# A change to a kernel

A Trainium2 kernel in raw Bass. Each change is traced through the code before it is run; then its result is given, and at the end why.

## The inputs

From the reference program:

~~~python
D_MODEL = 1024
BATCH = 1
SEQ = 256
DEPTH = 1
DEC_BATCH = 8
DEC_SEQ = 8
PAST_LEN = 2048
PAGE_SIZE = 128
MIX_WIDTH = D_MODEL
POOL_WIDTH = MIX_WIDTH // 2
POOL_WINDOWS = (2, 4, 8, 16)
POOL_GROUPS = len(POOL_WINDOWS)
POOL_GROUP_DIM = POOL_WIDTH // POOL_GROUPS
POOL_MAX = max(POOL_WINDOWS)
DN_WIDTH = MIX_WIDTH - POOL_WIDTH
DN_HEAD_DIM = 128
DN_HEADS = DN_WIDTH // DN_HEAD_DIM
CONV_W = 4
DN_CHUNK = 64
IN_WIDTH = POOL_WIDTH + 4 * DN_WIDTH + 2 * DN_HEADS
N_EXPERTS = 32
TOP_K = 4
D_FF = D_MODEL
SWIGLU_LIMIT = 7.0
SWIGLU_ALPHA = 1.702
MOE_BLOCK = 128
PLE_DIM = 256
NORM_EPS = 1e-6
kernel_name = "hybrid_pool_gdn_moe_ple_step"
~~~

The reference program's inputs, by name, type and shape:

~~~text
x_prompt: float32 [1, 256, 1024]
x_sample: float32 [8, 8, 1024]
state_pool: float32 [1, 8, 15, 512]
state_conv: float32 [1, 8, 3, 1536]
state_ssm: float32 [1, 8, 4, 128, 128]
p_prompt: float32 [1, 1, 256, 256]
p_sample: float32 [1, 8, 8, 256]
ln_mix: float32 [1, 1024]
w_in: float32 [1, 1024, 2568]
pool_w: float32 [1, 4, 128, 128]
pool_scale: float32 [1, 512]
conv_w: float32 [1, 4, 1536]
a_log: float32 [1, 4]
dt_bias: float32 [1, 4]
dn_norm: float32 [1, 128]
w_out: float32 [1, 1024, 1024]
ln_moe: float32 [1, 1024]
router_w: float32 [1, 1024, 32]
router_b: float32 [1, 32]
w_gate: float32 [1, 32, 1024, 1024]
b_gate: float32 [1, 32, 1024]
w_up: float32 [1, 32, 1024, 1024]
b_up: float32 [1, 32, 1024]
w_down: float32 [1, 32, 1024, 1024]
b_down: float32 [1, 32, 1024]
ln_ple: float32 [1, 1024]
w_ple_gate: float32 [1, 1024, 1024]
w_ple: float32 [1, 256, 1024]
final_norm: float32 [1024]
~~~

## The kernel

This version passes the check below. Parts that the changes do not touch are left out, as marked.

~~~python
from contextlib import ExitStack
import concourse.bass as bass
from concourse import mybir
F32 = mybir.dt.float32
I32 = mybir.dt.int32
BF16 = mybir.dt.bfloat16
ALU = mybir.AluOpType
ACT = mybir.ActivationFunctionType
AX_X = mybir.AxisListType.X
P = 128
D_MODEL = 1024
KT = D_MODEL // P
SEQ = 256
DB, DS = 8, 8
NSAMP = DB * DS
T = SEQ + NSAMP
TILES = [(0, P), (P, P), (SEQ, NSAMP)]
NT = len(TILES)
POOL_W = 512
WINDOWS = (2, 4, 8, 16)
PG = len(WINDOWS)
PH = max(WINDOWS) - 1
HEADS = 4
CONV = 4
CH = CONV - 1
QKV_T = 3 * HEADS
IN_W = POOL_W + 4 * HEADS * P + 2 * HEADS
NB_IN = 5
E = 32
# ... lines 30 to 41 left out
RING = 8
SLOT = 4096
CPM = 4
RPP = 4
# ... lines 46 to 48 left out
UEW = (PH + SEQ) + DB * (PH + DS)
QEW = (CH + SEQ) + DB * (CH + DS)
LEVELS = 7
OV_MAX = (T * TOPK - 1) // CAP
WIDE = 96
# ... lines 54 to 59 stand in the diff
NORMED = [4, 5, 6, 7, 0, 1, 2, 3]
# ... lines 61 to 71 left out
    def step(ins, s=None, value=None):
        s = own if s is None else s
        counts[s.name] = counts.get(s.name, 0) + 1
        ins.then_inc(s, 1)
        eng.wait_ge(s, counts[s.name] if value is None else value)
    return step
def trunk_kernel(nc, d, o):
    with ExitStack() as ctx:
        def sb(name, shape, dt=F32):
            return ctx.enter_context(nc.sbuf_tensor(name, shape, dt))
        def sem(name):
            return ctx.enter_context(nc.semaphore(name))
        ring = sb("ring", [P, RING, SLOT])
        X = sb("x_resid", [P, NT * D_MODEL])
        H = sb("h_region", [P, QKV_T * T])
        HT = sb("ht_region", [P, KT * T])
        Q = sb("q_region", [P, QKV_T * QEW])
        U = sb("u_region", [P, PG * UEW])
        Z = sb("z_region", [P, 2 * D_MODEL])
        ident = sb("ident", [P, P])
# ... lines 92 to 94 left out
        seg = sb("seg", [NSAMP, NSAMP])
# ... lines 96 to 101 left out
        wrout = sb("wrout", [P, KT, E])
# ... lines 103 to 106 left out
        ov_e = sb("ov_e", [P, OV_MAX], I32)
# ... lines 108 to 119 stand in the diff
        onesab = sb("onesab", [P, 2, 32])
        tok = sb("tok", [P, 3, NT, 8])
        ptmp = sb("ptmp", [P, UEW])
        iti = ptmp[:, 0:P].bitcast(I32)
        PS = ctx.enter_context(nc.psum_tensor("ps", [P, 8, 512], F32))
# ... lines 125 to 127 left out
        hT = HT[:, :].rearrange("p (k t) -> p k t", k=KT)
# ... lines 129 to 147 left out
        gc = sm(30, NT, HEADS)
        egc = sm(42, NT, HEADS)
        kdec = sm(54, NT, HEADS)
# ... lines 151 to 156 left out
        oss = sm(150, 4)
        ssb = sm(148, 1)
        sqb = [X[:, i * T:(i + 1) * T] for i in range(HEADS)]
        bat = X[:, 0:T]
        nkq = X[:, HEADS * T:HEADS * T + T]
        poolw = ring[:, 5, 0:512].rearrange("p (g d) -> p g d", g=PG)
        clast = ring[:, 5, 512:512 + QKV_T * DB * CH]
        ulast = ring[:, 5, 800:800 + PG * NSAMP]
# ... lines 165 to 170 stand in the diff
        corners = [slice(0, 64), slice(64, P)]
# ... lines 172 to 181 left out
        scratch = [quads(X[:, :], P), quads(ring[:, 0, :], P), quads(hmid[:, :].bitcast(F32), NSAMP)]
        hq = [hmid[:, :].bitcast(F32)[:, i * 256:(i + 1) * 256].rearrange("p (h t) -> p h t", h=HEADS) for i in range(6)]
        u_over = [scratch[0][0], scratch[1][0], hq[3]]
        p_over = [scratch[0][5], scratch[1][5], hq[5]]
        sqo = [scratch[0][0], scratch[1][2], scratch[1][0][0:NSAMP]]
# ... lines 187 to 193 stand in the diff
              ring[0:NSAMP, 0, 3072:3584].rearrange("p (h d) -> p h d", h=HEADS)]
        qS2 = ring[0:NSAMP, 0, 3584:4096].rearrange("p (h d) -> p h d", h=HEADS)
# ... lines 196 to 201 left out
        outrow = ring[:, 6, :]
# ... lines 203 to 230 left out
        rs = hmid[:, :].bitcast(F32)
# ... lines 232 to 237 stand in the diff
        cnt = rs[:, 608:640]
# ... lines 239 to 316 left out
        kq_rows = sem("kq_rows")
# ... lines 318 to 321 left out
        g_step = sem("g_step")
# ... lines 323 to 335 stand in the diff
        g_ready = sem("g_ready")
# ... lines 337 to 342 stand in the diff
        ssm_stored = sem("ssm_stored")
        hist_stored = sem("hist_stored")
# ... lines 345 to 363 left out
        uses, fills = {}, [0] * 8
# ... lines 365 to 368 left out
        def nxt(name, banks=range(8)):
            banks = list(banks)
            use(name, banks[rr[0] % len(banks)])
            rr[0] += 1
        for n in (["vecA"] + [f"hT{t}{hf}" for t in range(NT) for hf in range(2)]
                  + ["pr8", "vec", "sc", "sp", "pr9", "ba", "pr10", "pr11", "bar", "pr4", "pr5", "pr6", "pr7",
                     "pr12", "nkq", "pr13", "pr14", "pr15", "gcs", "pr0", "egs", "tok", "pr1", "pr2", "pr3"]
# ... lines 376 to 403 stand in the diff
        for n, b in (("pT0", 0), ("pT1", 1), ("pp00", 2), ("pp10", 3), ("pp20", 4), ("pp01", 5), ("pp11", 1)):
# ... lines 405 to 413 left out
        def bank(name):
            return PS[:, uses[name][0], :]
# ... lines 416 to 423 left out
        def is_filled(eng, name):
            b, k = uses[name]
            eng.wait_ge(filled[b], k + 1)
        def is_drained(eng, name):
            b, k = uses[name]
            eng.wait_ge(drained[b], k + 1)
        def fsem(name):
            return filled[uses[name][0]]
        def dsem(name):
            return drained[uses[name][0]]
# ... lines 434 to 457 left out
        def _(sp):
# ... lines 459 to 496 left out
            sp.dma_start(wrout[:, :, :], d["router_w"][0].rearrange("(k p) e -> p k e", p=P)).then_inc(wrout_in, 16)
# ... lines 498 to 504 stand in the diff
                    load_half(sp, RING + 1, (0, 1), 0, chunk_in[RING + 1])
# ... lines 506 to 511 stand in the diff
                    for q in range(2):
# ... lines 513 to 522 stand in the diff
# ... lines 523 to 632 left out
        def _(pool):
# ... lines 634 to 675 left out
            for part in range(3):
                rows = slice(part * E, (part + 1) * E)
                step(g.tensor_copy(ident3[rows, :], ident[rows, part * E:part * E + EPAD]))
            step(g.memset(rank[:, E:EPAD, :], -1.0))
# ... lines 680 to 692 stand in the diff
# ... lines 693 to 703 left out
            for c in range(PG):
# ... lines 705 to 707 left out
                for k in range(c + 1):
# ... lines 709 to 711 left out
                    step(g.tensor_tensor(dst[:, off:UEW], src[:, off:UEW], src[:, 0:UEW - off], ALU.add),
# ... lines 713 to 724 stand in the diff
        def _(act):
            step = chain(act, a_step)
            a = nc.scalar
            def copy(out, in_, name):
                is_filled(act, name)
                step(a.activation(out, in_, ACT.Copy), dsem(name), uses[name][1] + 1)
# ... lines 731 to 750 left out
                step(ins, dsem("sp") if c == PG - 1 else None, uses["sp"][1] + 1)
# ... lines 752 to 799 left out
            step(a.activation(egs[:, :, :], bank("egs")[:, 0:HEADS * DB].rearrange("p (h b) -> p h b", h=HEADS),
                              ACT.Exp), dsem("egs"), uses["egs"][1] + 1)
            silu_conv(11)
            evacuate(1)
            act.wait_ge(v_mark, VM["tok"])
            step(a.activation(rinv, norms[:, :, 0::2], ACT.Sqrt), a_mark, AM["rinv"])
# ... lines 806 to 822 stand in the diff
                for h in range(HEADS):
                    last = h == HEADS - 1
# ... lines 825 to 845 stand in the diff
                step(a.activation(hT[:, g, :], bank(nm)[:, 0:T], ACT.Copy, scale=vec("pool_scale", g)), dsem(nm), uses[nm][1] + 1)
# ... lines 847 to 887 left out
# ... lines 888 to 893 stand in the diff
            copy(hT[:, 0:4, P:SEQ], bank("rT10").rearrange("p (k t) -> p k t", k=4), "rT10")
# ... lines 895 to 1047 left out
        def _(pe):
            mm = nc.tensor.matmul
            seen = [0] * 8
            def fill(name):
                b, k = uses[name]
                assert k == seen[b], (name, k, seen[b])
                seen[b] += 1
                can_fill(pe, name)
                return PS[:, b, :]
            def tr(out, in_):
                n = in_.shape[0]
                return nc.tensor.transpose(out, in_, ident[0:n, 0:n])
# ... lines 1060 to 1077 left out
                last.then_inc(fsem("sp"), 1)
# ... lines 1079 to 1100 left out
            def gate_inputs():
# ... lines 1102 to 1104 left out
                for k in range(KT):
                    c0 = 32 * (k % 4)
                    last = mm(ps[c0:c0 + 32, 0:T], wtail[:, k, :], hT[:, k, :], start=False, stop=(k >= 4),
                              tile_position=(0, c0), skip_group_check=True)
                last.then_inc(fsem("ba"), 1)
# ... lines 1110 to 1114 left out
            def sums(ps, half):
                for h in range(HEADS):
# ... lines 1117 to 1134 stand in the diff
                    pe.nop().then_inc(win_used, 1)
# ... lines 1136 to 1153 left out
            sums(nps, 1).then_inc(fsem("nkq"), 1)
# ... lines 1155 to 1159 left out
            last.then_inc(fsem("gcs"), 1)
# ... lines 1161 to 1180 left out
            def blocks(t):
                return list(zip(corners, crossed))[0:2 if t < 2 else 1]
            def key_turns(prefix, c0):
                for u, (u0, m) in enumerate(TILES):
                    ps = fill(f"{prefix}{u}")
                    for h in range(HEADS):
                        last = tr(ps[0:m, h * P:(h + 1) * P], ct[:, c0 + h, u0:u0 + m])
                    last.then_inc(fsem(f"{prefix}{u}"), 1)
# ... lines 1189 to 1211 stand in the diff
                ps = fill(f"kqs{r}")
                for h in range(HEADS):
                    for j in range(4):
# ... lines 1215 to 1227 stand in the diff
                ps = fill(f"pm{g}")
                mm(ps[:, 0:SEQ], poolw[:, g, :], prompt_cols(ue, g, PH), start=True, stop=True)
                mm(ps[:, SEQ:T], poolw[:, g, :], sample_cols(ue, g, PH), start=True, stop=True
                   ).then_inc(fsem(f"pm{g}"), 1)
            def block_products(s, t):
# ... lines 1233 to 1235 left out
                for h in range(HEADS):
# ... lines 1237 to 1241 left out
                    if h == HEADS - 1:
                        if psq is not None:
                            last_q.then_inc(fsem(q), 1)
# ... lines 1245 to 1252 stand in the diff
                    if s == LEVELS - 1 and t == 1:
                        pool_product(3)
                    if s == 1:
                        is_drained(pe, f"T{t}")
# ... lines 1257 to 1266 left out
                    for h in range(HEADS):
# ... lines 1268 to 1273 stand in the diff
                    is_drained(pe, f"P{s}{t}")
                    if s == LEVELS - 1:
# ... lines 1276 to 1278 left out
                                      start=True, stop=True)
# ... lines 1280 to 1285 stand in the diff
                ps = fill(f"oT{t}")
# ... lines 1287 to 1299 stand in the diff
                if n == P:
# ... lines 1301 to 1329 left out
            def logits(t, ks=range(KT)):
                t0, n = TILES[t]
                ps = bank(f"lg{t}") if ks[0] else fill(f"lg{t}")
                for k in ks:
# ... lines 1334 to 1339 stand in the diff
                for k in ks:
                    last = mm(ps[:, 0:256], hT[:, k, P:SEQ], wo[k][:, c0:c0 + 256], start=(k == 0), stop=(k == KT - 1))
                if KT - 1 in ks:
                    last.then_inc(fsem(name), 1)
# ... lines 1344 to 1349 stand in the diff
            is_drained(pe, "QT22")
# ... lines 1351 to 1374 left out
            projection_part(0, 0, range(4, 8), ps_a)
# ... lines 1376 to 1387 stand in the diff
            is_drained(pe, "oT1")
            projection_part(1, 0, range(8), fill("op10"))
# ... lines 1390 to 1402 stand in the diff
# ... lines 1403 to 1420 left out
            mm(ps[:, E:2 * E], strictb[:, :], selb[:, 2, :], start=False, stop=True).then_inc(fsem("rkA"), 1)
# ... lines 1422 to 1549 left out
                                                 **({"tile_position": (0, s0_)} if width < CAP else {}))
# ... lines 1551 to 1731 left out
        def _(dve):
# ... lines 1733 to 1735 left out
            def mark(ins, name):
                marked[0] += 1
                assert VM[name] == marked[0], (name, VM[name], marked[0])
                ins.then_inc(v_mark, 1)
                dve.wait_ge(v_mark, marked[0])
            def drain(ins, name):
                step(ins, dsem(name), uses[name][1] + 1)
            def over(ap, h, m):
                n = ap.shape[0]
                return ap.unsqueeze(2).broadcast_to([n, h, m])
            def heads(ap, m):
                n = ap.shape[0]
                return ap.unsqueeze(1).broadcast_to([n, HEADS, m])
# ... lines 1749 to 1777 left out
            def conv(c):
# ... lines 1779 to 1781 left out
                for out, col in ((ct[:, c, 0:SEQ], lambda j: qe[:, c, j:j + SEQ]),
# ... lines 1783 to 1785 left out
                    for j in range(1, CONV):
                        ins = v.scalar_tensor_tensor(out=out, in0=col(j), scalar=vec("conv_w", j * QKV_T + c),
# ... lines 1788 to 1792 left out
            drain(v.tensor_copy(bat, bank("ba")[:, 0:T]), "ba")
# ... lines 1794 to 1803 left out
            mark(v.tensor_scalar(gl[:, :, :], tmp12[:, :, :], 0.0, None, ALU.max), "ba")
# ... lines 1805 to 1818 left out
            drain(v.tensor_copy(nkq, bank("nkq")[:, 0:T]), "nkq")
            is_filled(dve, "gcs")
            for t, (t0, n) in enumerate(TILES):
                step(v.tensor_copy(gc[0:n, t, :], bank("gcs")[0:n, t * 4:t * 4 + 4]))
                ins = v.tensor_copy(egl[0:n, t, :], bank("gcs")[0:n, 12 + t * 4:16 + t * 4])
                drain(ins, "gcs") if t == NT - 1 else step(ins)
            mark(v.tensor_tensor(kdec[:, :, :], egl[:, :, :], gc[:, :, :], ALU.subtract), "gcs")
# ... lines 1826 to 1828 left out
            for t, (t0, n) in enumerate(TILES):
                ins = v.tensor_scalar(norms[0:n, t], bank("tok")[0:n, t * 8:(t + 1) * 8], EPS, None, ALU.add)
# ... lines 1831 to 1836 stand in the diff
# ... lines 1837 to 1842 left out
            def pool_group(c):
                w = WINDOWS[c]
                dve.wait_ge(g_ready, c + 1)
                pv = ptmp[:, :].unsqueeze(1)
                iv = inv16[:, 0:w]
                step(v.tensor_tensor(ptmp[:, PH:PH + w], ptmp[:, PH:PH + w], iv, ALU.mult))
                u0 = ue[:, c, PH:PH + w]
                step(v.tensor_tensor(u0, ptmp[:, PH:PH + w], u0, ALU.subtract))
                u1 = ue[:, c, PH + w:PH + SEQ]
                step(v.scalar_tensor_tensor(out=u1, in0=ptmp[:, PH + w:PH + SEQ], scalar=1.0 / w, in1=u1,
                                            op0=ALU.mult, op1=ALU.subtract))
                u2 = sample_cols(ue, c, PH)
                step(v.scalar_tensor_tensor(out=u2, in0=sample_cols(pv, 0, PH), scalar=1.0 / w, in1=u2,
                                            op0=ALU.mult, op1=ALU.subtract), d_ready)
# ... lines 1857 to 1871 stand in the diff
                drain(v.tensor_tensor(At, ps4(f"qk{t}", n, n), D, ALU.mult), f"qk{t}")
                step(v.tensor_tensor(N, N, over(bet2[0:n, t, :], HEADS, n), ALU.mult))
                if t < 2:
# ... lines 1875 to 1906 stand in the diff
                    n = TILES[t][1]
                    is_filled(dve, f"P{s}{t}")
                    if s == LEVELS - 1:
                        drain(v.tensor_copy(scratch[t][5][64:P, :, 0:64], ps4(f"P{s}{t}", P, P)[64:P, :, 0:64]), f"P{s}{t}")
                        continue
                    rows = slice(0, P) if t < 2 else corners[1]
# ... lines 1913 to 1915 left out
                for t in ts:
                    n = TILES[t][1]
                    for nm, m in ((f"Q{s}{t}", 4), (f"QT{s}{t}", 3)):
                        if nm in uses:
# ... lines 1920 to 1931 left out
                            if t == 2:
                                if m == 4:
                                    drain(v.tensor_tensor(out, out, ps[lo], ALU.subtract), nm)
                                elif s == 2:
                                    drain(v.tensor_tensor(scratch[t][3], out[hi], ps[hi], ALU.subtract), nm)
                                else:
# ... lines 1938 to 1943 stand in the diff
                drain(v.tensor_tensor(vN[0:n, t], ps4(name, n, P), over(bet2[0:n, t, :], HEADS, P), ALU.mult), name)
# ... lines 1945 to 1954 left out
            def output_turned(t):
# ... lines 1956 to 1958 left out
                drain(v.scalar_tensor_tensor(out=hT[:, 4:8, t0:t0 + n], in0=ps4(f"oT{t}", P, n),
# ... lines 1960 to 1963 left out
# ... lines 1964 to 1969 stand in the diff
            step(v.tensor_tensor(E1, ps4("kS1", P, P), over(egc[:, 1, :], HEADS, P), ALU.mult))
            drain(v.tensor_tensor(vN[:, 1], vN[:, 1], E1, ALU.subtract), "kS1")
            output_turned(0)
            is_filled(dve, "o2")
            drain(v.tensor_tensor(oN[2], ps4("o2", NSAMP, P), qS2, ALU.add), "o2")
# ... lines 1975 to 1988 left out
            def add_projection(t):
                dve.wait_ge(xagain_in[t], 16)
                for hf in range(2):
                    add_half(t, hf)
                mark(v.memset(small[:, 159:160], 0.0), f"x2{t}")
# ... lines 1994 to 1998 left out
            def state_add(h):
                dve.wait_ge(s0_scaled, h + 1)
                for q in range(2):
                    nm = f"ns{h}{'ab'[q]}"
                    is_filled(dve, nm)
                    sv = s0[:, 4 * q:4 * q + 4, h, :]
                    drain(v.tensor_tensor(sv, sv, ps4(nm, P, P), ALU.add), nm)
# ... lines 2006 to 2035 left out
# ... lines 2036 to 2044 stand in the diff
# ... lines 2045 to 2064 left out
            drain(v.tensor_copy(hT[:, 6:8, P:SEQ], bank("rT11b")[:, 0:2 * P].rearrange("p (k t) -> p k t", k=2)), "rT11b")
# ... lines 2066 to 2101 left out
            for a_ in range(2):
                cols = slice(a_ * CAP, (a_ + 1) * CAP)
                ins = v.tensor_tensor(Sgat[:, :, cols], Ssel[:, :, cols],
# ... lines 2105 to 2289 left out
            def add_last(t, hf):
# ... lines 2291 to 2294 left out
                ins = v.tensor_tensor(xs, bank(nm)[0:n, :], xs, ALU.add)
# ... lines 2296 to 2374 left out
~~~

## The check

Each version is built for the chip and then run in the instruction-level simulator with its race detector on. The run must end, and the outputs must be finite and agree with the reference within bounds. A version can fail by a data race, a semaphore race, a deadlock, NaN or inf, wrong values, a read of memory that it has not written, or a refusal by the build. The simulator fills memory that was never written with NaN and refuses most reads of bytes that still belong to an earlier tile.

## Change 1, to the kernel above

~~~diff
--- before.py
+++ after.py
@@ -54,6 +54,9 @@
 OV_CHUNKS = 6
 OV_USES = 10
 HIST_STORES = 3 + DB
+STATE_ORDER = [0, 2, 1, 3]
+def state_rows(h):
+    return slice(0, NSAMP) if h < 2 else slice(NSAMP, P)
 ROOT_D = D_MODEL ** -0.5
 IN_ORDER = [2, 1, 3, 0, 4]
 CONVS = [4, 5, 6, 7, 0, 1, 2, 3, 8, 9, 10, 11]
@@ -108,12 +111,13 @@
         ov_n = sb("ov_n", [P, 1], I32)
         bias_s = sb("bias_s", [3 * E, 1536])
         hmid = sb("hmid", [P, NT * D_MODEL], BF16)
-        vmb = hmid[0:NSAMP, 1024:3072].bitcast(F32).rearrange("p (x b d) -> p x b d", x=2, b=4)
+        vmb = hmid[:, 1024:3072].bitcast(F32).rearrange("p (x b d) -> p x b d", x=2, b=4)
         brow = sb("brow", [P, E])
         onesb = sb("onesb", [P, P], BF16)
         strictb = sb("strictb", [P, P], BF16)
         selb = sb("selb", [P, NT, E], BF16)
-        seg4 = sb("seg4", [NSAMP, 4])
+        seg4 = sb("seg4", [P, 4])
+        ident4 = sb("ident4", [P, E])
         epsb = sb("epsb", [P, 2])
         zerob = sb("zerob", [E, T], BF16)
         sel8 = sb("sel8", [P, 8])
@@ -165,6 +169,7 @@
         uplast = ring[:, 5, 1056:1056 + PG * PH]
         cplast = ring[:, 5, 1120:1120 + QKV_T * CH]
         norms, bet2, rinv, qeps = tok[:, 0], tok[:, 1, :, 0:HEADS], tok[:, 1, :, HEADS:8], tok[:, 2, :, 0:HEADS]
+        negc = tok[:, 2, :, HEADS:8]
         convord = {c: i for i, c in enumerate(CONVS)}
         fullmask = H[:, 3072:3072 + (LEVELS - 1) * P].rearrange("p (s d) -> p s d", s=LEVELS - 1)
         lmc = lmask[:, 0:3, :].rearrange("p s d -> p (s d)").rearrange("p (s c) -> p s c", s=LEVELS - 1)
@@ -187,7 +192,7 @@
         kN = Q[:, 0:1536].rearrange("p (t h d) -> p t h d", t=NT, h=HEADS)
         vN = Q[:, 1536:3072].rearrange("p (t h d) -> p t h d", t=NT, h=HEADS)
         S1 = Q[:, 3072:3584].rearrange("p (h d) -> p h d", h=HEADS)
-        kqS = HT[:, 1280:2304].rearrange("p (r f) -> p r f", r=2)
+        kqS = ring[:, 6, 1024:2048].rearrange("p (r f) -> p r f", r=2)
         kqc = Q[:, 3584:4096].rearrange("p (h b c) -> p h b c", h=HEADS, b=DB // 2)
         kqrow = Q[0:NSAMP, 3072:4096].rearrange("p (q f) -> p q f", q=2)
         oN = [scratch[0][5], scratch[1][5],
@@ -232,6 +237,7 @@
         def rt(i):
             return rs[:, i * 96:96 + i * 96].rearrange("p (t e) -> p t e", t=NT)
         Lg, gtm, eqm, cum, sel, exq = (rt(i) for i in range(6))
+        lgp = [rs[:, 1216:1344], None, rs[:, 1344:1408]]
         m8 = rs[:, 576:600].rearrange("p (t e) -> p t e", t=NT)
         ngt = rs[:, 600:603]
         den = rs[:, 603:606]
@@ -323,13 +329,13 @@
         v_mark = sem("v_mark")
         a_mark = sem("a_mark")
         VM = {n: i + 1 for i, n in enumerate(
-            ["bat", "ba", "sp_in", "g", "gcs", "nkq", "tok"] + [f"diff{t}" for t in range(NT)] + [f"U{t}" for t in range(NT)]
+            ["bat", "ba", "sp_in", "g", "gcs", "nkq", "tok", "negc"] + [f"U{t}" for t in range(NT)]
             + ["kd", "kS2", "os0", "rs0", "os2", "rs2", "os1", "rs1", "x20", "S2", "x22", "S0", "r0", "r2", "sel0", "m80", "x21a", "sel2", "m82",
                "x21b", "ssel02", "sse", "x21c", "r1", "sel1", "m81", "ssel1", "sgat", "table"]
             + [f"moe{t}" for t in range(NT)] + ["rs3"]
             + ["y0", "yout0", "y2a", "y2b", "sse2", "yout2a", "yout2", "y10", "y11a", "sse1", "y11b", "yout1a", "yout1"])}
         AM = {n: i + 1 for i, n in enumerate(
-            ["ssa0", "ssa1", "ssa2", "exps", "ea", "lg", "gexp", "rinv"] + [f"E{t}" for t in range(NT)]
+            ["ssa0", "ssa1", "ssa2", "exps", "ea", "lg", "gexp", "rinv"]
             + ["sq0", "or0", "sq2", "or2", "sq1", "or1", "ss20", "h30", "ss22", "h32", "ss21m", "ss21b", "h31",
                "exq0", "exq2", "exq1"]
             + [f"ss3{t}" for t in range(NT)] + ["ss40", "sg2", "ss42a", "ss42", "ss41a", "ss41"])}
@@ -337,6 +343,7 @@
         small_zero = sem("small_zero")
         acc_pool = sem("acc_pool")
         vmasked = sem("vmasked")
+        v_high = sem("v_high")
         packed = sem("packed")
         poolw_in = sem("poolw_in")
         pool_stored = sem("pool_stored")
@@ -376,28 +383,30 @@
                   ):
             nxt(n)
         for n, b in (("G0", 0), ("kk0", 3), ("qk0", 4), ("G1", 5), ("kk1", 1), ("qk1", 7), ("G2", 2), ("kk2", 6), ("qk2", 0),
-                     ("pr16", 5), ("npp", 3), ("nps", 4), ("pr17", 2), ("vN0", 3), ("vN1", 4), ("vN2", 5), ("pr18", 1),
-                     ("kN0", 7), ("kN1", 2), ("kN2", 3), ("T0", 4), ("T1", 5), ("T2", 6), ("kqs0", 0), ("kqs1", 1),
-                     ("pr19", 7), ("cnp", 2), ("cns", 3)):
+                     ("pr16", 5), ("npp", 3), ("nps", 4), ("pr17", 2), ("kqs0", 1), ("kqs1", 7), ("vN0", 3), ("vN1", 4),
+                     ("vN2", 5), ("T0", 0), ("T1", 6), ("T2", 2), ("pr18", 7), ("P10", 1), ("P11", 0), ("P12", 6),
+                     ("Q10", 2), ("QT10", 3), ("Q11", 4), ("QT11", 5), ("Q12", 1), ("QT12", 0), ("kN0", 6), ("kN1", 7),
+                     ("kN2", 2), ("P20", 3), ("P21", 4), ("P22", 5), ("pr19", 1), ("Q20", 0), ("QT20", 6), ("Q21", 7),
+                     ("QT21", 2), ("QT22", 3)):
             use(n, b)
         rr[0] = 4
-        for s in range(1, LEVELS):
-            ts = [t for t in range(NT) if t < 2 or s < 3]
-            if s >= 4:
-                nxt(f"pm{s - 4}")
+        for s in range(3, LEVELS):
+            ts = range(2)
             for t in ts:
                 nxt(f"P{s}{t}")
                 if s == LEVELS - 1 and t == 0:
                     nxt("pm3")
+            if s < LEVELS - 1:
+                nxt(f"pm{s - 3}")
             for t in ts:
                 if s < LEVELS - 1 and (t < 2 or s < 2):
                     nxt(f"Q{s}{t}")
                 nxt(f"QT{s}{t}")
         for n in ["v0", "v2", "S1", "o0", "kS1", "o2", "qS1", "oT0", "op00", "v1", "op01", "oT2", "o1", "S2", "oT1",
-                  "ns0a", "ns0b", "ns1a", "ns1b", "op20", "op21", "ns2a", "ns2b", "ns3a", "ns3b", "rT00", "rT01",
-                  "op10", "rT2", "lg0"]:
+                  "ns0a", "ns0b", "ns2a", "ns2b", "op20", "op21", "ns1a", "ns1b", "ns3a", "ns3b", "rT00", "rT01",
+                  "op10", "rT2"]:
             nxt(n)
-        for n, b in (("op11a", 5), ("op11b", 6), ("rT10", 7), ("lg2", 0), ("rkA", 1), ("lg1", 4), ("rT11a", 1), ("rT11b", 0),
+        for n, b in (("lp0", 4), ("op11a", 5), ("lp2", 0), ("lg0", 1), ("op11b", 6), ("rT10", 7), ("lg2", 2), ("rkA", 1), ("lg1", 4), ("rT11a", 1), ("rT11b", 0),
                      ("ga", 2), ("gb", 3), ("rkB", 1), ("sgt", 5), ("xta", 6), ("xtb", 7)):
             use(n, b)
         base = list(fills)
@@ -498,7 +507,7 @@
             sp.dma_start(poolw, d["pool_w"][0].rearrange("g c e -> c g e")).then_inc(poolw_in, 16)
             is_drained(sp, "vecA"), is_drained(sp, "vec"), is_drained(sp, "sc"), is_drained(sp, "sp")
             sp.dma_start(s0, d["state_ssm"][0].rearrange("b h d e -> d b h e")).then_inc(s0_in, 16)
-            for c in range(1, 5):
+            def reload(c):
                 sp.wait_ge(win_used, c + 1)
                 if c == 1:
                     load_half(sp, 1, (0, 1), 1, chunk_in[1])
@@ -506,6 +515,18 @@
                 else:
                     cc = RING + 3 if c == 3 else c
                     load_chunk(sp, cc, (0, 1), chunk_in[cc])
+            for c in range(1, 4):
+                reload(c)
+            is_drained(sp, "npp"), is_drained(sp, "nps")
+            sp.dma_start(o[3][0, 0].rearrange("t (c p) -> (t c) p", p=P), outrow[0:QKV_T * CH, 3 * P:4 * P]
+                         ).then_inc(hist_stored, 16)
+            sp.dma_start(o[6][0].rearrange("b r (c p) -> (b r c) p", p=P).rearrange("(i q) p -> q i p", i=3),
+                         outrow[0:4 * DB * CH, 4 * P:7 * P].rearrange("q (i p) -> q i p", i=3)).then_inc(hist_stored, 16)
+            sp.dma_start(o[2][0, 0].rearrange("r (c p) -> (r c) p", p=P), outrow[0:PG * PH, 0:P]).then_inc(hist_stored, 16)
+            for b in range(DB):
+                p0, c0 = b % 4 * DS * PG, P + b // 4 * P
+                sp.dma_start(o[5][0, b, PH - DS:PH, :].rearrange("s (c p) -> (s c) p", p=P),
+                             outrow[p0:p0 + DS * PG, c0:c0 + P]).then_inc(hist_stored, 16)
             is_drained(sp, "kqs0"), is_drained(sp, "kqs1")
             for r in range(2):
                 for j in range(4):
@@ -513,10 +534,12 @@
                         p0 = 32 * j + 16 * q + 8 * (j % 2)
                         b = 4 * r + j
                         sp.dma_start(kqrow[b * DS:(b + 1) * DS, q], kqS[p0:p0 + DS, r]).then_inc(kq_rows, 16)
-            is_filled(sp, "nps"), is_filled(sp, "cns")
+            sp.dma_start(o[5][0, :, 0:PH - DS, :], d["state_pool"][0, :, DS:PH, :]).then_inc(pool_stored, 16)
             sp.wait_ge(hist_stored, 16 * HIST_STORES)
+            sp.wait_ge(kq_rows, 16 * 16)
             sp.dma_start(ring[:, 6, :].rearrange("p (k f) -> p k f", k=4),
                          d["w_out"][0, 0:512].rearrange("(k p) f -> p k f", p=P)).then_inc(wout_in[0], 16)
+            reload(4)
             is_filled(sp, "pm3")
             sp.dma_start(ring[:, 5, :].rearrange("p (k f) -> p k f", k=4),
                          d["w_out"][0, 512:1024].rearrange("(k p) f -> p k f", p=P)).then_inc(wout_in[1], 16)
@@ -680,13 +703,16 @@
             step(g.tensor_copy(onesb[:, :], ones[:, :]))
             step(g.tensor_copy(strictb[:, :], strict[:, :]))
             step(g.memset(selb[:, NT - 1, :], 0.0))
+            step(g.tensor_tensor(ident4[:, :], ident[:, 0:E], ident[:, E:2 * E], ALU.add))
+            step(g.tensor_tensor(ident4[:, :], ident4[:, :], ident[:, 2 * E:3 * E], ALU.add))
+            step(g.tensor_tensor(ident4[:, :], ident4[:, :], ident[:, 3 * E:4 * E], ALU.add))
             step(g.tensor_tensor(sel8[:, :], ident[:, 0:8], ident[:, 32:40], ALU.add))
             step(g.tensor_tensor(sel8[:, :], sel8[:, :], ident[:, 64:72], ALU.add))
             step(g.tensor_tensor(sel8[:, :], sel8[:, :], ident[:, 96:104], ALU.add))
             step(g.memset(onesab[:, :, :], 0.0))
             step(g.memset(onesab[:, 0, 0:16], 1.0))
             step(g.memset(onesab[:, 1, 16:32], 1.0))
-            step(g.tensor_tensor(seg4[:, :], seg[:, 0:NSAMP // 2:DS], seg[:, NSAMP // 2:NSAMP:DS], ALU.add))
+            step(g.tensor_tensor(seg4[0:NSAMP, :], seg[:, 0:NSAMP // 2:DS], seg[:, NSAMP // 2:NSAMP:DS], ALU.add))
             step(g.memset(gate[:, E:EPAD, :], 0.0), consts)
             pool.wait_ge(h_ready, NT)
             is_drained(pool, "sc")
@@ -713,12 +739,13 @@
                          g_ready if k == c else None)
                     src = dst
             is_drained(pool, "v2")
-            for h in range(HEADS):
+            for i, h in enumerate(STATE_ORDER):
+                rows = state_rows(h)
                 if h >= 2:
-                    is_filled(pool, f"ns{h - 2}b")
-                step(g.tensor_tensor(vmb[:, h % 2], vN[0:NSAMP, 2, h, :].unsqueeze(1).broadcast_to([NSAMP, 4, P]),
-                                     seg4[:, :].unsqueeze(2).broadcast_to([NSAMP, 4, P]), ALU.mult), vmasked)
-                if h == 1:
+                    pool.wait_ge(v_high, 2)
+                step(g.tensor_tensor(vmb[rows, h % 2], vN[rows, 2, h, :].unsqueeze(1).broadcast_to([NSAMP, 4, P]),
+                                     seg4[rows, :].unsqueeze(2).broadcast_to([NSAMP, 4, P]), ALU.mult), vmasked)
+                if i == 1:
                     is_filled(pool, "qS1")
                     step(g.memset(H[NSAMP:P, 2 * D_MODEL:3 * D_MODEL], 0.0), h3_zero)
         @block.scalar
@@ -806,17 +833,28 @@
             evacuate(2)
             evacuate(3)
             step(a.activation(oss[:, 1:2], epsb[:, 0:1], ACT.Exp))
+            act.wait_ge(v_mark, VM["negc"])
             for t, (t0, n) in enumerate(TILES):
-                act.wait_ge(v_mark, VM[f"diff{t}"])
-                step(a.activation(scratch[t][0], scratch[t][0], ACT.Exp), a_mark, AM[f"E{t}"])
+                nm = f"G{t}"
+                is_filled(act, nm)
+                for h in range(HEADS):
+                    last = h == HEADS - 1
+                    step(a.activation(scratch[t][0][:, h, :], bank(nm)[0:n, h * n:(h + 1) * n], ACT.Exp,
+                                      bias=negc[0:n, t, h:h + 1]), dsem(nm) if last else None, uses[nm][1] + 1 if last else None)
             act.wait_ge(bias_ready, 16 * 12)
-            copy(outrow[0:PG * PH, 0:P], bank("npp")[0:PG * PH, 0:P], "npp")
+            is_filled(act, "npp")
+            step(a.activation(outrow[0:PG * PH, 0:P], bank("npp")[0:PG * PH, 0:P], ACT.Copy))
+            copy(outrow[0:4 * DB * CH, 4 * P:7 * P], bank("npp")[0:4 * DB * CH, P:4 * P], "npp")
+            is_filled(act, "nps")
+            step(a.activation(outrow[0:QKV_T * CH, 3 * P:4 * P], bank("nps")[0:QKV_T * CH, 2 * P:3 * P], ACT.Copy))
             copy(outrow[:, P:3 * P], bank("nps")[:, 0:2 * P], "nps")
             evacuate(16)
             for q in range(2):
                 step(a.activation(kqc[:, :, :, q * 16:q * 16 + 16],
                                   ct[:, 4 * q:4 * q + 4, SEQ:T].rearrange("p h (b c) -> p h b c", c=16), ACT.Copy), kq_packed)
             evacuate(17)
+            for r in range(2):
+                copy(kqS[:, r], bank(f"kqs{r}"), f"kqs{r}")
             for t, (t0, n) in enumerate(TILES):
                 nm = f"vN{t}"
                 is_filled(act, nm)
@@ -825,21 +863,16 @@
                     step(a.activation(vN[0:n, t, h], bank(nm)[0:n, h * P:(h + 1) * P], ACT.Copy, scale=rinv[0:n, t, h:h + 1]),
                          dsem(nm) if last else None, uses[nm][1] + 1 if last else None)
             evacuate(18)
+            act.wait_ge(v_mark, VM["gcs"])
+            for t, (t0, n) in enumerate(TILES):
+                nm = f"kN{t}"
+                is_filled(act, nm)
+                for h in range(HEADS):
+                    last = h == HEADS - 1
+                    rows = slice(0, n) if t < 2 else state_rows(h)
+                    step(a.activation(kN[rows, t, h], bank(nm)[0:n, h * P:(h + 1) * P], ACT.Copy, scale=kdec[0:n, t, h:h + 1]),
+                         dsem(nm) if last else None, uses[nm][1] + 1 if last else None)
             evacuate(19)
-            for r in range(2):
-                copy(kqS[:, r], bank(f"kqs{r}"), f"kqs{r}")
-            copy(outrow[0:QKV_T * CH, 3 * P:4 * P], bank("cnp")[0:QKV_T * CH, 0:P], "cnp")
-            copy(outrow[0:4 * DB * CH, 4 * P:7 * P], bank("cns")[0:4 * DB * CH, 0:3 * P], "cns")
-            act.dma_start(o[3][0, 0].rearrange("t (c p) -> (t c) p", p=P), outrow[0:QKV_T * CH, 3 * P:4 * P]
-                          ).then_inc(hist_stored, 16)
-            act.dma_start(o[6][0].rearrange("b r (c p) -> (b r c) p", p=P).rearrange("(i q) p -> q i p", i=3),
-                          outrow[0:4 * DB * CH, 4 * P:7 * P].rearrange("q (i p) -> q i p", i=3)).then_inc(hist_stored, 16)
-            act.dma_start(o[2][0, 0].rearrange("r (c p) -> (r c) p", p=P), outrow[0:PG * PH, 0:P]).then_inc(hist_stored, 16)
-            for b in range(DB):
-                p0, c0 = b % 4 * DS * PG, P + b // 4 * P
-                act.dma_start(o[5][0, b, PH - DS:PH, :].rearrange("s (c p) -> (s c) p", p=P),
-                              outrow[p0:p0 + DS * PG, c0:c0 + P]).then_inc(hist_stored, 16)
-            act.dma_start(o[5][0, :, 0:PH - DS, :], d["state_pool"][0, :, DS:PH, :]).then_inc(pool_stored, 16)
             def pool_scaled(g):
                 nm = f"pm{g}"
                 is_filled(act, nm)
@@ -888,6 +921,9 @@
             square_of(2, h3[0:NSAMP, 2, :], x3[0:NSAMP, 2, :], ss[:, 2:3])
             step(a.activation(rstd[0:NSAMP, 2:3], ss[0:NSAMP, 2:3], ACT.Sqrt, bias=epsb[0:NSAMP, 0:1]), a_mark, AM["ss22"])
             copy(hT[:, :, SEQ:T], bank("rT2").rearrange("p (k t) -> p k t", k=KT), "rT2")
+            act.wait_ge(v_mark, VM["S0"])
+            copy(lgp[0], bank("lp0")[:, 0:P], "lp0")
+            copy(lgp[2], bank("lp2")[:, 0:NSAMP], "lp2")
             scaled(2)
             act.wait_ge(v_mark, VM["x21a"])
             square_of(1, h3[:, 1, 0:512], x3[:, 1, 0:512], ss[:, 1:2])
@@ -1117,18 +1153,20 @@
                     last = mm(ps[32 * h:32 * h + 32, 0:T], onesab[:, half, :], sqb[h], start=False, stop=(half == 1),
                               tile_position=(0, 32 * h), skip_group_check=True)
                 return last
-            def project(c):
+            def project(c, ks=range(KT)):
                 i = IN_ORDER.index(c // 4)
                 if c % 4 == 0:
                     pe.wait_ge(win_in[i], 16)
                 w = ring[:, i, :].rearrange("p (k c) -> p k c", k=KT)
                 name = f"pr{c}"
-                ps = fill(name)
-                for k in range(KT):
+                ps = bank(name) if ks[0] else fill(name)
+                for k in ks:
                     if c == 4 * IN_ORDER[0] and k == KT // 2:
                         pe.wait_ge(win_half, 16)
                     last = mm(ps[:, 0:T], w[:, k, (c % 4) * P:(c % 4 + 1) * P], hT[:, k, :],
                               start=(k == 0), stop=(k == KT - 1))
+                if KT - 1 not in ks:
+                    return
                 last.then_inc(fsem(name), 1)
                 if c % 4 == 3:
                     is_filled(pe, name)
@@ -1189,23 +1227,15 @@
             project(16)
             pe.wait_ge(packed, QKV_T + PG + 2)
             ps = fill("npp")
-            tr(ps[0:PG * PH, 0:P], uplast).then_inc(fsem("npp"), 1)
+            tr(ps[0:PG * PH, 0:P], uplast)
+            for i in range(3):
+                last = tr(ps[0:4 * DB * CH, (i + 1) * P:(i + 2) * P], clast[:, i * 96:(i + 1) * 96])
+            last.then_inc(fsem("npp"), 1)
             ps = fill("nps")
             for i in range(2):
-                last = tr(ps[:, i * P:(i + 1) * P], ulast[:, i * P:(i + 1) * P])
-            last.then_inc(fsem("nps"), 1)
+                tr(ps[:, i * P:(i + 1) * P], ulast[:, i * P:(i + 1) * P])
+            tr(ps[0:QKV_T * CH, 2 * P:3 * P], cplast).then_inc(fsem("nps"), 1)
             project(17)
-            key_turns("vN", 8)
-            project(18)
-            key_turns("kN", 4)
-            for t, (t0, n) in enumerate(TILES):
-                pe.wait_ge(v_mark, VM[f"U{t}"])
-                ps = fill(f"T{t}")
-                for h in range(HEADS):
-                    for cs, oc in blocks(t):
-                        last = mm(ps[cs, h * 64:(h + 1) * 64], u_over[t][oc, h, 0:64], ident[oc, oc],
-                                  start=True, stop=True)
-                last.then_inc(fsem(f"T{t}"), 1)
             pe.wait_ge(s0_in, 16)
             pe.wait_ge(kq_packed, 2)
             for r in range(2):
@@ -1215,13 +1245,17 @@
                         last = mm(ps[32 * j:32 * j + 32, h * P:(h + 1) * P], kqc[:, h, (4 * r + j) // 2],
                                   s0[:, 4 * r + j, h, :], start=True, stop=True, tile_position=(0, 32 * j))
                 last.then_inc(fsem(f"kqs{r}"), 1)
-            project(19)
-            ps = fill("cnp")
-            tr(ps[0:QKV_T * CH, 0:P], cplast).then_inc(fsem("cnp"), 1)
-            ps = fill("cns")
-            for i in range(3):
-                last = tr(ps[0:4 * DB * CH, i * P:(i + 1) * P], clast[:, i * 96:(i + 1) * 96])
-            last.then_inc(fsem("cns"), 1)
+            key_turns("vN", 8)
+            for t, (t0, n) in enumerate(TILES):
+                pe.wait_ge(v_mark, VM[f"U{t}"])
+                ps = fill(f"T{t}")
+                for h in range(HEADS):
+                    for cs, oc in blocks(t):
+                        last = mm(ps[cs, h * 64:(h + 1) * 64], u_over[t][oc, h, 0:64], ident[oc, oc],
+                                  start=True, stop=True)
+                last.then_inc(fsem(f"T{t}"), 1)
+            near, far = range(0, KT // 2), range(KT // 2, KT)
+            project(18, near)
             def pool_product(g):
                 pe.wait_ge(poolw_in, 16)
                 pe.wait_ge(d_ready, g + 1)
@@ -1245,8 +1279,6 @@
                         last.then_inc(fsem(qt), 1)
             for s in range(1, LEVELS):
                 ts = [t for t in range(NT) if t < 2 or s < 3]
-                if s >= 4:
-                    pool_product(s - 4)
                 for t in ts:
                     n = TILES[t][1]
                     sc = scratch[t]
@@ -1268,6 +1300,10 @@
                         for cs, oc in blocks(t):
                             last = mm(ps[oc, h * 64:(h + 1) * 64], sc[2][cs, h, cs], sc[4][cs, h, 0:64], start=True, stop=True)
                     last.then_inc(fsem(f"P{s}{t}"), 1)
+                if s < 3:
+                    project(17 + s, (far, near)[s - 1])
+                elif s < LEVELS - 1:
+                    pool_product(s - 3)
                 for t in ts:
                     n = TILES[t][1]
                     sc = scratch[t]
@@ -1280,6 +1316,10 @@
                         last.then_inc(fsem(f"QT{s}{t}"), 1)
                         continue
                     block_products(s, t)
+                if s == 1:
+                    key_turns("kN", 4)
+                if s == 2:
+                    project(19, far)
             def turn_outputs(t):
                 t0, n = TILES[t]
                 pe.wait_ge(v_mark, VM[f"rs{t}"])
@@ -1287,13 +1327,15 @@
                 for h in range(HEADS):
                     last = tr(ps[:, h * n:(h + 1) * n], oN[t][0:n, h, :])
                 last.then_inc(fsem(f"oT{t}"), 1)
-            def state_update(h):
-                pe.wait_ge(vmasked, h + 1)
-                for q in range(2):
-                    nm = f"ns{h}{'ab'[q]}"
-                    rows = slice(q * NSAMP // 2, (q + 1) * NSAMP // 2)
-                    mm(fill(nm), kN[rows, 2, h, :], vmb[rows, h % 2].rearrange("p b d -> p (b d)"), start=True, stop=True
-                       ).then_inc(fsem(nm), 1)
+            def state_updates(i):
+                pe.wait_ge(vmasked, 2 * i + 2)
+                for h in STATE_ORDER[2 * i:2 * i + 2]:
+                    for q in range(2):
+                        nm = f"ns{h}{'ab'[q]}"
+                        r0 = state_rows(h).start + q * NSAMP // 2
+                        rows = slice(r0, r0 + NSAMP // 2)
+                        mm(fill(nm), kN[rows, 2, h, :], vmb[rows, h % 2].rearrange("p b d -> p (b d)"), start=True,
+                           stop=True, tile_position=(r0, 0)).then_inc(fsem(nm), 1)
             wo = [ring[:, 6 - k // 4, k % 4 * D_MODEL:(k % 4 + 1) * D_MODEL] for k in range(KT)]
             def full_product(prefix, t, w):
                 t0, n = TILES[t]
@@ -1334,6 +1376,20 @@
                     last = mm(ps[0:n, 0:E], hT[:, k, t0:t0 + n], wrout[:, k, :], start=(k == 0), stop=(k == KT - 1))
                 if KT - 1 in ks:
                     last.then_inc(fsem(f"lg{t}"), 1)
+            def logit_parts(t):
+                t0, n = TILES[t]
+                ps = fill(f"lp{t}")
+                mm(ps[:, 0:n], zerob[:, 0:P], zerob[:, 0:n], start=True, stop=False, skip_group_check=True)
+                for k in range(KT):
+                    c0 = E * (k % 4)
+                    last = mm(ps[c0:c0 + E, 0:n], wrout[:, k, :], hT[:, k, t0:t0 + n], start=False, stop=(k >= 4),
+                              tile_position=(0, c0), skip_group_check=True)
+                last.then_inc(fsem(f"lp{t}"), 1)
+            def logit_sum(t):
+                n = TILES[t][1]
+                is_drained(pe, f"lp{t}")
+                ps = fill(f"lg{t}")
+                mm(ps[0:n, 0:E], lgp[t], ident4[:, :], start=True, stop=True).then_inc(fsem(f"lg{t}"), 1)
             def last_projection(name, ks, signal=None):
                 ps = bank(name) if ks[0] else fill(name)
                 c0 = 512 + (name == "op11b") * 256
@@ -1344,6 +1400,8 @@
                 if signal:
                     last.then_inc(signal, 1)
             pe.wait_ge(v_mark, VM["kd"])
+            for t in range(NT):
+                is_drained(pe, f"kN{t}")
             is_drained(pe, f"QT{LEVELS - 1}0")
             per_head("v0", P, P, lambda h: scratch[0][3][:, h, :], lambda h: vN[:, 0, h, :])
             pe.wait_ge(v_mark, VM["kS2"])
@@ -1376,12 +1434,10 @@
             projection_part(0, 1, range(4, 8), ps_b)
             per_head("S2", P, P, lambda h: kN[:, 1, h, :], lambda h: vN[:, 1, h, :])
             turn_outputs(1)
-            state_update(0)
-            state_update(1)
+            state_updates(0)
             is_drained(pe, "oT2")
             full_product("op", 2, wo)
-            state_update(2)
-            state_update(3)
+            state_updates(1)
             pe.wait_ge(v_mark, VM["x20"])
             turn_raw("rT00", 0, range(0, 4))
             turn_raw("rT01", 0, range(4, 8))
@@ -1390,13 +1446,15 @@
             pe.wait_ge(v_mark, VM["x22"])
             turn_raw("rT2", 2, range(8))
             is_drained(pe, "rT00"), is_drained(pe, "rT01")
-            logits(0)
+            logit_parts(0)
             last_projection("op11a", range(0, 4))
+            is_drained(pe, "rT2")
+            logit_parts(2)
+            logit_sum(0)
             last_projection("op11b", range(0, 4), wo_used)
             pe.wait_ge(v_mark, VM["x21a"])
             turn_raw("rT10", 1, range(0, 4))
-            is_drained(pe, "rT2")
-            logits(2)
+            logit_sum(2)
             def gather(k0, fills):
                 for hf in range(2):
                     ps, sm_ = fills(k0 + hf)
@@ -1831,6 +1889,7 @@
                 drain(ins, "tok") if t == NT - 1 else step(ins)
             step(v.tensor_scalar(qeps, norms[:, :, 1::2], float(P * P) * EPS, None, ALU.mult))
             mark(v.memset(oss[:, 0:1], 0.0), "tok")
+            mark(v.tensor_scalar(negc, gc[:, :, :], -1.0, None, ALU.mult), "negc")
             step(v.reciprocal(bet2[0:P, 0:2], norms[:, 0:2, 0::2]))
             step(v.reciprocal(bet2[0:NSAMP, 2], norms[0:NSAMP, 2, 0::2]))
             step(v.tensor_tensor(bet2, bet2, beta[:, :, :], ALU.mult))
@@ -1857,15 +1916,10 @@
                 step(v.memset(small[:, 159:160], 0.0), acc_pool)
             def ps4(name, n, m):
                 return bank(name)[0:n, 0:HEADS * m].rearrange("p (h t) -> p h t", h=HEADS)
-            for t, (t0, n) in enumerate(TILES):
-                D = scratch[t][0]
-                is_filled(dve, f"G{t}")
-                drain(v.tensor_tensor(D, ps4(f"G{t}", n, n), over(gc[0:n, t, :], HEADS, n), ALU.subtract), f"G{t}")
-                mark(v.tensor_scalar(D, D, 0.0, None, ALU.min), f"diff{t}")
             for t, (L, one, t0, n) in enumerate(tilepart):
                 D, At, N, Um, Tm, Pm = scratch[t]
-                dve.wait_ge(a_mark, AM[f"E{t}"])
-                step(v.tensor_tensor(D, D, heads(L[0:n, 0:n], n), ALU.mult))
+                is_drained(dve, f"G{t}")
+                step(v.scalar_tensor_tensor(out=D, in0=D, scalar=1.0, in1=heads(L[0:n, 0:n], n), op0=ALU.min, op1=ALU.mult))
                 is_filled(dve, f"kk{t}")
                 drain(v.tensor_tensor(N, ps4(f"kk{t}", n, n), D, ALU.mult), f"kk{t}")
                 is_filled(dve, f"qk{t}")
@@ -1875,32 +1929,28 @@
                     for cs, oc in zip(corners, crossed):
                         step(v.tensor_tensor(Pm[oc, :, 0:64], N[cs, :, cs], heads(lmc[cs, 0, :], 64), ALU.mult))
                     mark(v.tensor_tensor(D[:, :, 0:64], heads(identc[:, :], 64), Pm[:, :, 0:64], ALU.subtract), f"U{t}")
-                    step(v.memset(Um[64:P, :, 0:64], 0.0))
                 else:
                     step(v.tensor_tensor(p_over[t][64:P], N, heads(lmc[0:n, 0, :], n), ALU.mult))
                     mark(v.tensor_tensor(u_over[t][64:P], heads(identc[64:P, :], n), p_over[t][64:P], ALU.subtract), f"U{t}")
-                is_filled(dve, "npp"), is_filled(dve, "nps")
-                pool_group(t)
-            dve.wait_ge(a_mark, AM["gexp"])
+                if t == 1:
+                    is_filled(dve, "npp"), is_filled(dve, "nps")
+                    pool_group(0)
+            pool_group(1)
             for t, (t0, n) in enumerate(TILES):
                 is_filled(dve, f"T{t}")
                 drain(v.tensor_copy(scratch[t][4][:, :, 0:64], ps4(f"T{t}", n, 64)), f"T{t}")
-                if t == 0:
-                    for u, (u0, m) in enumerate(TILES):
-                        is_filled(dve, f"kN{u}")
-                        drain(v.tensor_tensor(kN[0:m, u], ps4(f"kN{u}", m, P), over(kdec[0:m, u, :], HEADS, P), ALU.mult), f"kN{u}")
-                    mark(v.memset(oss[:, 0:1], 0.0), "kd")
-            pool_group(3)
+            for t in range(2):
+                step(v.memset(scratch[t][3][64:P, :, 0:64], 0.0))
+            mark(v.memset(oss[:, 0:1], 0.0), "kd")
+            dve.wait_ge(a_mark, AM["gexp"])
             kqr = [kqrow[:, q].rearrange("p (h d) -> p h d", h=HEADS) for q in range(2)]
             def sample_state_rows(s):
-                if s == 4:
+                if s == 5:
                     dve.wait_ge(kq_rows, 16 * 16)
                     step(v.tensor_tensor(oN[2], kqr[1], over(egc[0:NSAMP, 2, :], HEADS, P), ALU.mult))
-                if s == 5:
+                if s == 6:
                     is_drained(dve, "vN2")
                     mark(v.tensor_tensor(vN[0:NSAMP, 2], vN[0:NSAMP, 2], oN[2], ALU.subtract), "kS2")
-                if s == 6:
-                    step(v.tensor_tensor(qS2, kqr[0], over(egc[0:NSAMP, 2, :], HEADS, P), ALU.mult))
             for s in range(1, LEVELS):
                 ts = [t for t in range(NT) if t < 2 or s < 3]
                 for t in ts:
@@ -1938,6 +1988,9 @@
                                     drain(v.tensor_tensor(out[hi], out[hi], ps[hi], ALU.subtract), nm)
                                 continue
                             drain(v.tensor_tensor(out, out, ps, ALU.subtract), nm)
+                if s < 3:
+                    pool_group(s + 1)
+            step(v.tensor_tensor(qS2, kqr[0], over(egc[0:NSAMP, 2, :], HEADS, P), ALU.mult))
             def new_value(t, name):
                 n = TILES[t][1]
                 is_filled(dve, name)
@@ -1964,6 +2017,8 @@
             is_filled(dve, "S1")
             drain(v.tensor_copy(S1, ps4("S1", P, P)), "S1")
             output_norm(0)
+            step(v.tensor_copy(seg4[NSAMP:P, :], seg4[0:NSAMP, :]), v_high)
+            step(v.tensor_copy(vN[NSAMP:P, 2, 2:HEADS, :], vN[0:NSAMP, 2, 2:HEADS, :]), v_high)
             E1, T1 = scratch[1][0], scratch[1][4]
             is_filled(dve, "kS1")
             is_drained(dve, "vN1")
@@ -2036,9 +2091,9 @@
             drain(v.tensor_copy(oss[:, 0:1], bank("S2")[:, 0:1]), "S2")
             output_turned(1)
             state_add(0)
+            state_add(2)
+            add_projection(2)
             state_add(1)
-            add_projection(2)
-            state_add(2)
             state_add(3)
             mark(v.memset(oss[:, 0:1], 0.0), "S0")
             second_rstd(0)
~~~

### Trace

1. Inventory, in diff order.
- Constants: `STATE_ORDER`, `state_rows`. Buffers: `vmb`, `seg4` to 128 partitions; new `ident4`, `negc` (tok slot 2, columns 4:8), `lgp` (rs 1216:1408); `kqS` to ring slot 6, columns 1024:2048.
- Marks: `diff*`, `E*` go, `negc` comes. New semaphore `v_high`.
- Bank table rewritten from `pr16` to the router.
- SP: history stores move in, `reload(4)` moves later. Pool: `ident4`, masks over two row halves.
- ACT: decay exp straight from PSUM, `npp`/`nps` carry the conv history, `kqs` and `kN` evacuated earlier, `lp0`/`lp2` copies.
- PE: split `project`, reordered turns, `state_updates`, `logit_parts`, `logit_sum`.
- DVE: G subtraction removed, min after exp, pool groups moved, high-half copies.

2. Slot 6. `outrow` writes 0:128, 128:384, 384:512 and 512:896; `kqS` takes 1024:2048. Is all of it read before `w_out` lands? Stores number 1+1+1+8 = 11 = `HIST_STORES`; row DMAs number 2·4·2 = 16. SP waits `hist_stored` 176 and `kq_rows` 256. The stores start only after `is_drained` on `npp` and `nps`, which the last copy from each bank signals. Closed.

3. Decay. ACT waits `VM["negc"]`, and DVE marks it after `tok`, matching the list. `qeps` uses columns 0:4 and `negc` 4:8: disjoint. The old form clamped before exp; now exp may be large where j<i, then `min` with 1.0 and the zero mask give 0. Could exp overflow to inf? The gate magnitudes are not printed; even inf becomes 1 and then 0. It remains a small doubt about a finiteness test on intermediates. DVE reads D after `is_drained(dve, f"G{t}")`, signalled by the fourth head only, and each earlier head was waited on by `step`.

4. Explicit banks through s=2. PE order: pr16(5), npp(3), nps(4), pr17(2), kqs0(1), kqs1(7), vN(3,4,5), T(0,6,2), pr18(7), P1(1,0,6), Q1/QT1(2,3,4,5,1,0), kN(6,7,2), P2(3,4,5), pr19(1), Q20(0), QT20(6), Q21(7), QT21(2), QT22(3). It equals the table. pr18 stays open in bank 7 over P1, whose banks are 1, 0, 6; pr19 stays open in bank 1 over Q2, which avoids 1. The Trainium skill's PSUM page says `first_mm` clears bits only in the accessed bank, so no partial sum is lost. ACT takes vN, pr18, kN, pr19 in PE's order.

5. Moved reads. `pool_scaled` overwrites `hT[:, 0..3]`; `project(19, far)` precedes `pool_product(0)` on PE, and matmuls complete in program order, so `pm0` filled covers it. The memsets of `scratch[t][3][64:P]` precede the P1 drains on DVE, and block products follow `is_drained(pe, f"P{s}{t}")`. `kd` no longer covers kN, but PE adds `is_drained(pe, f"kN{t}")` for all three.

6. Sample state. For h=2,3, kN, vN, seg4 and vmb use rows 64:128. DVE writes the upper seg4 and vN: two steps, `v_high` reaches 2, and Pool waits 2. PE waits `vmasked` 2, then 4. Row starts 0, 32, 64, 96 agree with `tile_position=(r0, 0)`. vmb's upper rows overlap hq[2] to hq[5], but Pool first waits `is_drained(pool, "v2")`, after the sample solve.

7. Router arithmetic. `logit_parts` zeros [128,n] with start, then eight matmuls accumulate into four 32-row strips. `ident4[p,e]` is 1 when p mod 32 = e, so `lgp.T @ ident4` sums the strips. `lgp` lies inside vmb's range (512:1536 in F32); ACT waits `VM["S0"]`, after all state products. Other rs slices in left-out lines cannot be judged.

8. Round-robin banks. From rr=4, s=3 takes seven: P30 4, P31 5, pm0 6, Q30 7, QT30 0, Q31 1, QT31 2. s=4 starts at 3, s=5 at 2, s=6 at 1: P60 1, pm3 2, P61 3, QT60 4, QT61 5. PE's calls agree. Then v0 6, v2 7, S1 0, o0 1, kS1 2, o2 3, qS1 4, oT0 5, op00 6, v1 7, op01 0, oT2 1, o1 2, S2 3, oT1 4, ns0a 5, ns0b 6, ns2a 7, ns2b 0, op20 1, op21 2, ns1a 3, ns1b 4, ns3a 5, ns3b 6, rT00 7, rT01 0, op10 1, rT2 2.

9. Explicit tail. lp0 4 follows ns1b; op11a 5 follows ns3a; lp2 0 follows rT01; lg0 1 follows **op10**. In the old table the same count puts op10 in 2, rT2 in 3, lg0 in 4 (after ns2a): lg0 did not stand behind op10.

10. Who drains op10, and when? It is tile 1's first half-projection, added to x by DVE; the mark for it is `x21a`, on which ACT squares `x3[:, 1, 0:512]` and PE turns rT10. The mark list, asserted in order, reads `"S0", "r0", "r2", "sel0", "m80", "x21a"`. `sel0` and `m80` are tile 0's selection and maxima, which need lg0. PE's `logit_sum(0)` does `fill("lg0")`, whose `can_fill` needs op10 drained. If DVE adds op10 just before `x21a`, it first waits for lg0 and PE waits for op10: a cycle. The body holding that add is left out, so an add before `sel0` with a late mark is not excluded; the mark order points against it, since PE and ACT wait for that mark.

11. Other tail edges: lg2 in bank 2 follows rT2, drained by ACT. lg1 in 4 follows lp0, also ACT. rkA in 1 follows lg0. None adds a cycle; ACT reaches both lp copies before its `x21a` wait.

12. Weighing. Data movement, marks and early banks hold. The strongest suspicion is op10 to lg0 to sel0 to x21a across bank 1, certain on every schedule if the add sits at its mark. Overflow in the exp is weaker. The forecast is a deadlock at lg0, with room for a pass because the deciding DVE lines are unprinted.

Verdict before the run: it deadlocks (chance of passing: 40 in 100).

### Result

The version deadlocked.

~~~text
DeadlockException: Deadlock detected!
simulate(): machine quiescent with 36 timeline(s) still parked — deadlock:
  core 0 I-155: parked on SemWait { wait: SyncWait { sync_type: semaphore, id: 172, ant_name: Some("wo_used"), wait_mode: sem_ge_imm, wait_value: Some(1), wait_reg: None }, receive_overhead_ns: 0 }
  core 0 I-1623: parked on SemWait { wait: SyncWait { sync_type: semaphore, id: 218, ant_name: Some("v_mark"), wait_mode: sem_ge_imm, wait_value: Some(28), wait_reg: None }, receive_overhead_ns: 8 }
  core 0 I-3208: parked on SemWait { wait: SyncWait { sync_type: semaphore, id: 198, ant_name: Some("drained1"), wait_mode: sem_ge_imm, wait_value: Some(16), wait_reg: None }, receive_overhead_ns: 29 }
  core 0 I-6506: parked on SemWait { wait: SyncWait { sync_type: semaphore, id: 190, ant_name: Some("filled1"), wait_mode: sem_ge_imm, wait_value: Some(17), wait_reg: None }, receive_overhead_ns: 7 }
[cut]
~~~

## Trying a fix

Step 10 found it. `drained1` 16 is `lg0` awaiting `op10`'s drain; `filled1` 17 awaits `lg0`; `v_mark` 28 is `x21a`. The message is cut. `("lg0", 1)` set it off; `lg0` needs a bank drained earlier, and bank 3, last `ns1a`, is drained before `S0`.

~~~diff
--- before.py
+++ after.py
@@ -407,5 +407,5 @@
                   "op10", "rT2"]:
             nxt(n)
-        for n, b in (("lp0", 4), ("op11a", 5), ("lp2", 0), ("lg0", 1), ("op11b", 6), ("rT10", 7), ("lg2", 2), ("rkA", 1), ("lg1", 4), ("rT11a", 1), ("rT11b", 0),
+        for n, b in (("lp0", 4), ("op11a", 5), ("lp2", 0), ("lg0", 3), ("op11b", 6), ("rT10", 7), ("lg2", 2), ("rkA", 1), ("lg1", 4), ("rT11a", 1), ("rT11b", 0),
                      ("ga", 2), ("gb", 3), ("rkB", 1), ("sgt", 5), ("xta", 6), ("xtb", 7)):
             use(n, b)
~~~

Bank 3 was last filled by `ns1a`, which `state_add(1)` drains before `S0`, so `lg0` no longer waits for `op10`. `gb` now follows `lg0` in bank 3 and `rkA` follows `op10` in bank 1, both in PE's order; PE has passed `x21a` by `rkA`. Fill counts adapt through `use`. A second fault in left-out router lines, such as a race on `lgp`, could still show, yet a pass is likelier. Chance of passing: 77 in 100.

The patched version passed the check.

The run confirms that `lg0` can be filled and that the cycle is gone in the simulator; the patched version was not run on a chip. The patch cures the fault: it changes one bank, adds no wait, and gives up no part of the change. `gb` now stands behind `lg0` in bank 3 instead of `ns1a`. No other printed place needs mending. That DVE drains `op10` late rested on left-out lines.

## Why change 1 failed

The rule is the code's own: a bank is refilled only after its previous use has been drained, so that drain must not need the new fill. Before change 1, `lg0` stood in bank 4 behind `ns2a`, which `state_add(2)` drained before mark `S0`; `op10` sat in bank 2.

The waits are real semaphore waits, and the Trainium skill's page on debugging hangs lists an unsatisfiable set of waits as a cause of hangs. A chip would hang too (not run).

The trace in hindsight. The trace's forecast was right, by the real cause. Steps 8 to 10 decided it, and the old positions in step 9 also recount correctly.

Step 1 is false in "`kqs` and `kN` evacuated earlier" as to `kN`: its evacuation moves from DVE to ACT, and its turns move from before the level loop to after the level-1 products.

Step 10 rested on the unprinted place of the `op10` add, which the results settle in favour of the cycle. The patched version keeps the exponential before the clamp, so step 3's overflow doubt is closed for these inputs. Step 7 left the unseen `rs` slices open, and the pass reports no fault there.

To carry over. When a change reshuffles a PSUM bank table, name for each moved fill the previous user of its bank, and check that the engine draining that user does not first need the new fill; an asserted mark order can show it.
